# A change to a kernel

A Trainium2 kernel in raw Bass. Each change is traced through the code before it is run; then its result is given, and at the end why.

## The inputs

From the reference program:

~~~python
D_MODEL = 1024
BATCH = 1
SEQ = 256
DEPTH = 1
PLE_DIM = 256
D_POOL = 512
POOL_WINDOWS = (2, 4, 8, 16)
N_POOL_GROUPS = len(POOL_WINDOWS)
POOL_GROUP = D_POOL // N_POOL_GROUPS
D_ATTN = D_MODEL - D_POOL
N_HEADS = 8
HEAD_DIM = D_ATTN // N_HEADS
MOBA_BLOCK = 256
MOBA_TOPK = 3
Q_CHUNK = 32
NUM_BUCKETS = 32
MAX_DISTANCE = 128
D_FF = 2816
CONV_WIDTH = 3
EPS = 1e-6
D_IN = D_POOL + 3 * D_ATTN
DEPTH_2 = 2
N_MEM = 256
N_MIXERS = 3
HEAD_DIM_2 = 64
MIX_HEADS = 12
MIX_WIDTH = MIX_HEADS * HEAD_DIM_2
XA_HEADS = 4
XA_WIDTH = XA_HEADS * HEAD_DIM_2
OUT_IN = MIX_WIDTH + XA_WIDTH
ROPE_THETA = 500000.0
ROT_DIM = HEAD_DIM_2 // 4
LN_EPS = 1e-5
RMS_EPS = 1e-6
DEEPNORM_ALPHA = (2.0 * DEPTH_2) ** 0.25
DEEPNORM_BETA = (8.0 * DEPTH_2) ** -0.25
NSA_KV_HEADS = 4
NSA_GROUP = MIX_HEADS // NSA_KV_HEADS
NSA_KV_WIDTH = NSA_KV_HEADS * HEAD_DIM_2
CMP_LEN = 32
CMP_STRIDE = 16
CMP_HIDDEN = 128
SEL_BLOCK = 64
SEL_TOPK = 16
WINDOW = 512
NSA_QBLOCK = 32
MLA_Q_RANK = 256
def setup_inputs(seed=0):
    out = dict(first_inputs(seed))
    for name, value in second_inputs(seed + 1).items():
        if name != "x":
            out[name + "_2"] = value
    return out
def setup_inputs(seed=0):
    import zlib
    import numpy as np
    out = dict(_drawn_inputs(seed))
    spreads = {}
    factors = {'conv_b': 3.584,
     'nsa_cmp_pe_2': 6.227,
     'mla_q_norm_2': 8.0,
     'mla_kv_norm_2': 8.0,
     'moe_b_grp_2': 6.314,
     'moe_b_exp_2': 8.0}
    for name, (base, spread) in spreads.items():
        noise = np.random.default_rng([zlib.crc32(name.encode()), seed]).standard_normal(out[name].shape)
        drawn = base * np.exp(spread * noise) if base else spread * noise
        out[name] = __import__('jax').numpy.asarray(drawn.astype(out[name].dtype))
    for name, factor in factors.items():
        out[name] = (out[name] * factor).astype(out[name].dtype)
    return out
~~~

## The kernel

This version passes the check below. Parts that the changes do not touch are left out, as marked.

~~~python
from contextlib import ExitStack
import numpy as np
import concourse.bass as bass
from concourse import mybir
F32 = mybir.dt.float32
F32R = mybir.dt.float32r
I32 = mybir.dt.int32
ALU = mybir.AluOpType
ACT = mybir.ActivationFunctionType
AX = mybir.AxisListType
T, D = 256, 1024
KC = 8
BIG = 1.0e30
# ... lines 14 to 17 left out
NCMP = 15
# ... lines 19 to 28 left out
def constants():
    ident = np.eye(128, dtype=np.float32)
    p = np.arange(128)[:, None]
    s = np.arange(256)[None, :]
    causal = np.where(s - 128 <= p, 0.0, BIG).astype(np.float32)
# ... lines 34 to 46 left out
    inv = np.concatenate([
        np.float32(500000.0) ** (-np.arange(0, 16, 2, dtype=np.float32) / np.float32(16)),
        np.float32(10000.0) ** (-np.arange(0, 32, 2, dtype=np.float32) / np.float32(32)),
    ]).astype(np.float32)
    end = np.arange(NCMP) * 16 + 31
    t = np.arange(256)
    cok = (end[None, :] <= t[:, None]).astype(np.float32).reshape(2, 128, NCMP).transpose(1, 0, 2)
    rank = np.array([4.0, 3.0, 2.0, 1.0], np.float32)
# ... lines 55 to 65 stand in the diff
for _p in range(1, 8):
    BLOCKS += [("g", _p), ("d", _p - 1), ("u", _p)]
BLOCKS.append(("d", 7))
NHALF = 15
# ... lines 70 to 75 stand in the diff
        for i in range(n):
            b = banks[i % len(banks)]
# ... lines 78 to 90 stand in the diff
        return self.full_sem[b], f + 1
    def sem_full(self, stage, i):
        return self.full_sem[self.at[stage, i][0]]
    def sem_empty(self, stage, i):
        return self.evac_sem[self.at[stage, i][0]]
    def empty(self, stage, i):
        b, _, d = self.at[stage, i]
        return self.evac_sem[b], d + 1
# ... lines 99 to 103 left out
class Own:
    def __init__(self, sem):
        self.sem, self.n = sem, 0
    def step(self, ins):
        self.n += 1
        ins.then_inc(self.sem, 1)
class Tally:
    def __init__(self):
        self.n = 0
    def next(self):
        self.n += 1
        return self.n
def build(nc, ins, out, const, onehot, scratch):
    ctx = ExitStack()
    with ctx:
        def sb(name, shape, dt=F32):
# ... lines 120 to 127 stand in the diff
        s_cast, s_cut, s_pc = sem("s_cast"), sem("s_cut"), sem("s_pc")
        s_hi = sem("s_hi")
        s_act, s_dve = sem("s_act"), sem("s_dve")
        s_sq, s_ssq = sem("s_sq"), sem("s_ssq")
# ... lines 132 to 137 stand in the diff
        s_mix = sem("s_mix")
        s_s, s_mx, s_ex, s_nm, s_pv = (sem(f"s_{n}") for n in ("s", "mx", "ex", "nm", "pv"))
        s_cv1, s_cv2, s_gl, s_h2h, s_h2 = (sem(f"s_{n}") for n in ("cv1", "cv2", "gl", "h2h", "h2"))
        s_gm = sem("s_gm")
        s_kcz, s_rope, s_sgt, s_kcm, s_hid, s_kcr, s_cse, s_csx, s_pcn = (
            sem(f"s_{n}") for n in ("kcz", "rope", "sgt", "kcm", "hid", "kcr", "cse", "csx", "pcn"))
        s_msq, s_mnorm, s_mrope, s_qr, s_kp = (sem(f"s_{n}") for n in ("msq", "mnorm", "mrope", "qr", "kp"))
        s_sel, s_gx, s_gw, s_gate, s_most, s_pos, s_join = (
            sem(f"s_{n}") for n in ("sel", "gx", "gw", "gate", "most", "pos", "join"))
        MOE = ("wf", "ga", "tf", "wb", "sc", "xa", "sl", "y0", "ht", "ba", "xb", "hm", "y1", "bb", "pl", "pg",
               "uf", "ua", "uv", "gh", "mo", "dn")
        s_m = [{n: sem(f"s_{n}{i}") for n in MOE} for i in range(2)]
        psum = [ctx.enter_context(nc.psum_tensor(f"ps{i}", [128, 512], F32)) for i in range(8)]
        B = Banks(psum, [sem(f"s_full{i}") for i in range(8)], [sem(f"s_evac{i}") for i in range(8)])
        slots = []
# ... lines 153 to 159 left out
        with ExitStack() as same:
            hTr, yTr = (same.enter_context(nc.sbuf_tensor(n, [128, KC, T], F32R)) for n in ("hTr", "yTr"))
# ... lines 162 to 164 left out
        cst = sb("cst", [128, C_ALL])
        colv = sb("colv", [128, 112])
        gains = [sb(f"gain{i}", [128, D]) for i in range(2)]
# ... lines 168 to 173 left out
        small = sb("small", [128, 1600])
        mkT = sb("mkT", [128, 2, 2, T])
        mv = sb("mv", [128, 2, 2, T])
# ... lines 177 to 179 left out
        ident = cst[:, C_ID:C_ID + 128]
        mask = cst[:, C_MASK:C_MASK + 256]
        cok = cst[:, C_COK:C_COK + 30].rearrange("p (t n) -> p t n", t=2)
# ... lines 183 to 194 left out
        mem = ar(2 * D).rearrange("p (t d) -> p t d", t=2)
        memT = ar(KC * T).rearrange("p (c t) -> p c t", c=KC)
# ... lines 197 to 201 left out
        rb = ar(384)
        pes = ar(128)
        btab = ar(8 * 256).rearrange("p (h s) -> p h s", h=8)
# ... lines 205 to 228 left out
        halves = [slots[i][:, h * 2048:h * 2048 + 2048] for i in (1, 0) for h in range(2)]
# ... lines 230 to 251 left out
        sq, rstd = sm(8), sm(4)
# ... lines 253 to 274 left out
        hid = sm(120).rearrange("p (k n) -> p k n", k=2)
        kcB = sm(180).rearrange("p (a c q n) -> p a c q n", a=2, c=3, q=2)
# ... lines 277 to 283 stand in the diff
        pin = zf[:, 6 * T:8 * T].rearrange("p (t d) -> p t d", t=2)
        def cols(w, kc, n0, n):
            return (lambda a: a[:, 0:kc * n].rearrange("p (c n) -> p c n", c=kc),
                    w[:, n0:n0 + n].rearrange("(c p) n -> p c n", p=128))
        w_in, w_up, w_down, w_n = ins["w_in"][0], ins["w_up"][0], ins["w_down"][0], ins["nsa_w_in_2"][0]
        w_m, w_kv, w_o2 = ins["mla_w_in_2"][0], ins["mem_w_kv_2"], ins["w_out_2"]
        units, piece, name_of = [], [], {}
        def unit(name, parts, m=0, n=0):
            u = len(units)
            name_of[name] = u
            before = units[u - 3]["parts_so_far"] if u >= 3 else 0
            units.append(dict(parts=parts, parts_so_far=before + len(parts), pieces=(len(piece), len(piece) + n)))
            for j in range(n):
# ... lines 297 to 309 stand in the diff
                            for gv in range(2)], 1024, 4)
        for u in range(6):
            n = min(4, NJ - 4 * u)
            unit(f"dn{u}", [(lambda a, n=n: a[:, 0:n * 1024].rearrange("p (c n) -> p c n", c=n),
# ... lines 314 to 331 left out
        def slot_of(name):
            return slots[name_of[name] % 3]
        def loaded(name):
            u = name_of[name]
            return s_w[u % 3], 16 * units[u]["parts_so_far"]
        def first_piece(name):
            return units[name_of[name]]["pieces"][0]
# ... lines 339 to 353 left out
        def block_done(kind, p):
            return 2 * BLOCKS.index((kind, p)) + 2
# ... lines 356 to 374 stand in the diff
        B.plan("dn", 4, [4, 5, 6, 7], own=False)
        B.work("ple", 4)
        B.work("x2", 4)
        B.work("pg", 4, own=False)
        B.work("x3", 4)
# ... lines 380 to 384 left out
        for stage, n in (("qt", 3), ("kt", 1), ("cs", 2), ("ks", 3), ("kw", 3), ("xq", 1), ("pt", 6)):
# ... lines 386 to 388 left out
        def moe_tiles(i):
# ... lines 390 to 394 left out
            settled[f"moe{i}"] = list(B.drains)
# ... lines 396 to 399 left out
        for stage, n in (("xq2", 1), ("cq", 1), ("ck", 1)):
# ... lines 401 to 410 left out
        def pair_jobs(heads, make, p0=0):
# ... lines 412 to 421 left out
        def moba(h, t):
            w = 128 * (t + 1)
            r, c = 64 * (h % 2), h // 2
            bt = btab[:, h, 128:256] if t == 0 else btab[:, h, :]
            return dict(S=[(qT[r:r + 64, c, t * 128:t * 128 + 128], kT[r:r + 64, c, 0:w], w, bt, None)],
                        v=[[vt[:, s, h * 64:h * 64 + 64] for s in range(2)]])
        def nsa(h, t):
            mk, w = msk(t)
            r, c, kv = 64 * (h % 2), h // 2, h // 3
            q = qT2[r:r + 64, c, t * 128:t * 128 + 128]
            return dict(
                S=[(q, ksT[r:r + 64, kv + 1 - h % 2, 0:w], w, mk, sgt[:, t, 3 * h + 1:3 * h + 2]),
# ... lines 434 to 437 left out
        def mla(h, t):
            mk, w = msk(t)
# ... lines 440 to 450 left out
        for jobs in attn:
            for j in jobs:
                j.update(J=count, q0=tiles[-1], todo=[(q, s) for q, sp in enumerate(j["S"]) for s in range(sp[2] // 128)])
                j["scale"] = [sp[4] for sp in j["S"]]
                tiles.append(tiles[-1] + len(j["S"]))
# ... lines 456 to 462 stand in the diff
                    return B.full(*stage_of[name])
                return s_cut, units[name_of[name]]["pieces"][1]
            names = list(name_of)
            def load(name, wait=True):
                u = name_of[name]
                if wait and u >= 3:
# ... lines 469 to 476 stand in the diff
                               ("mla_kv_norm_2", 1), ("conv_w", 66), ("conv_b", 22)):
                src = ins[name]
# ... lines 479 to 482 left out
                e.dma_start(rows[at:at + view, :], src).then_inc(s_early, 16)
                at += view
            e.dma_start(relx[0:32, :], ins["rel_bias"]).then_inc(s_early, 16)
            e.dma_start(oh[0:33, :], onehot).then_inc(s_early, 16)
            for k in range(2):
                e.dma_start(pes[16 * k:16 * k + 16, :],
                            ins["nsa_cmp_pe_2"][0, k].rearrange("(c q) d -> c (q d)", q=2)).then_inc(s_early, 16)
            pcol = ins["positions_2"].rearrange("a t -> t a")
            for t in range(2):
                e.dma_start(posi[:, t:t + 1], pcol[t * 128:t * 128 + 128, :]).then_inc(s_early, 16)
# ... lines 493 to 499 stand in the diff
                e.dma_start(wge[:, i, :, 4:20], ins["moe_w_exp_2"][i].rearrange("(c p) n -> p c n", p=128)).then_inc(s_small, 16)
                e.dma_start(bge[:, i, 0:4], ins["moe_b_grp_2"][i].partition_broadcast(128)).then_inc(s_small, 16)
# ... lines 502 to 513 stand in the diff
                c = src.shape[1]
                dst = halves[n % NHALF].rearrange("p (c n) -> p c n", c=c)
                e.dma_start(dst, src).then_inc(s_wh[n % NHALF], 16)
            def expert_loads(i, held, after):
# ... lines 518 to 542 left out
                with e.Else():
                    for n in range(NHALF, 96):
                        kind, p = BLOCKS[(n - NHALF) // 4]
# ... lines 546 to 558 left out
            for t in range(2):
                e.wait_ge(s_x[t], 7)
                e.dma_start(out[0, t * 128:t * 128 + 128, :], x[:, t, :]).then_inc(s_out, 16)
            e.wait_ge(s_out, 32)
        def tensor_program(e):
            def claim(stage, i):
                sem_, n = B.free(stage, i)
                if n:
                    e.wait_ge(sem_, n)
                return B.ap(stage, i)
            def await_empty(*stages):
                for stage in stages:
                    for sem_, n in B.all_empty(stage):
                        e.wait_ge(sem_, n)
            def turn_row(stage, i0, t, src):
                for c in range(2):
                    bk = claim(stage, i0 + c)
                    for q in range(4):
                        kc = 4 * c + q
                        ins_ = e.transpose(bk[:, q * 128:q * 128 + 128], src[:, t, kc * 128:kc * 128 + 128], ident)
                    ins_.then_inc(B.sem_full(stage, i0 + c))
            def turn_cols(stage, src, c0, chunks, step=128):
                for c in range(0, chunks, 2):
                    bk = claim(stage, c // 2)
                    m = min(2, chunks - c)
                    for q in range(2 * m):
# ... lines 585 to 593 stand in the diff
                        ins_ = e.matmul(bk[:, q * 256:q * 256 + 256], wv[:, k, q * 128:q * 128 + 128], memT[:, k, :],
                                        start=(k == 0), stop=(k == KC - 1))
# ... lines 596 to 608 stand in the diff
                return ins_
            def cut(p):
                e.wait_ge(s_cut, p + 1)
                return [a[:, 0:piece[p][2]] for a in pieces[p % 4]]
# ... lines 613 to 633 left out
            def pairs(c, h):
# ... lines 635 to 645 left out
            def attention(a):
# ... lines 647 to 650 left out
                for u in range(n + 3):
                    if u < n:
# ... lines 653 to 659 left out
                        for q in range(len(two[0]["S"])):
                            for j in two:
                                lq, kk, w, mk, gt = j["S"][q]
# ... lines 663 to 665 left out
                    if 2 <= u <= n + 1:
                        for i in (2 * u - 4, 2 * u - 3):
                            j = jobs[i]
                            bk = claim(f"t{a}", i)
                            e.wait_ge(s_nm, j["J"] + 1)
                            for o, (q, s) in enumerate(j["todo"]):
# ... lines 672 to 677 stand in the diff
                        if t == 0:
                            claim(f"o{a}", two[0]["pair"])
                        ob = B.ap(f"o{a}", two[0]["pair"])
                        for i in (2 * u - 6, 2 * u - 5):
                            e.wait_ge(*B.empty(f"t{a}", i))
# ... lines 683 to 690 left out
            e.wait_ge(s_cst, 16)
            for t in range(2):
                e.wait_ge(s_z, t + 1)
                turn_row("h1", 2 * t, t, z)
            await_empty("h1")
            h1 = (hTr, yTr)
            feat3("u", 0, h1, 512, pairs, first_piece("in0"))
            e.wait_ge(s_early, 16 * 14)
            bk = claim("rows", 0)
            e.transpose(bk[:, 0:NROWS], rows[0:NROWS, :], ident[0:NROWS, 0:NROWS]).then_inc(B.sem_full("rows", 0))
            bk = claim("rb", 0)
            e.wait_ge(s_relx, 1)
            e.matmul(bk[0:8, 0:384], relx[0:33, :], oh[0:33, :], start=True, stop=True).then_inc(B.sem_full("rb", 0))
# ... lines 704 to 716 stand in the diff
                bk = claim("mix", g)
                e.wait_ge(s_mix, g + 1)
# ... lines 719 to 736 stand in the diff
            e.wait_ge(s_p, 16)
            bk = claim("p", 0)
            for q in range(4):
                ins_ = e.transpose(bk[:, q * 128:q * 128 + 128], pin[:, q % 2, (q // 2) * 128:(q // 2) * 128 + 128], ident)
            ins_.then_inc(B.sem_full("p", 0))
# ... lines 742 to 757 left out
            e.wait_ge(*loaded("ple"))
            await_empty("p")
            wv = slot_of("ple")[:, 0:2048].rearrange("p (c n) -> p c n", c=2)
            for o in range(4):
# ... lines 762 to 766 left out
                ins_.then_inc(B.sem_full("ple", o))
# ... lines 768 to 791 left out
            for kv in range(2):
                wv = slot_of("cmp")[:, kv * 2048:kv * 2048 + 2048].rearrange("p (c h) -> p c h", c=16)
# ... lines 794 to 948 left out
            def many_tokens(i, s):
# ... lines 950 to 966 left out
                for ex in range(16):
# ... lines 968 to 977 left out
                    for f in range(4):
# ... lines 979 to 982 left out
                        for gv in range(2):
                            for c in range(KC):
                                wv = half_view("gu"[gv], p, ee, c // 4)
# ... lines 986 to 1012 left out
            def project(n):
                part, kind = n // 2, n % 2
# ... lines 1015 to 1024 left out
            def turn_heads(n):
                part, kind = n // 2, n % 2
# ... lines 1027 to 1051 left out
        def vector_program(e):
            own, root, hi, job_tile = Own(s_dve), Tally(), Tally(), Tally()
            def settle():
                e.wait_ge(s_dve, own.n)
            def evac(stage, i, dst, src, scale=None, full=None):
                e.wait_ge(*(full or B.full(stage, i)))
                if scale is None:
                    e.tensor_copy(dst, src).then_inc(B.sem_empty(stage, i))
                else:
                    e.tensor_scalar(dst, src, scale, None, ALU.mult).then_inc(B.sem_empty(stage, i))
            def low(stage, i, dst, src, high, scale=None):
                e.wait_ge(s_hi, hi.next())
# ... lines 1064 to 1068 left out
            def cut(p0, p1):
                for p in range(p0, p1):
                    u, j, m = piece[p]
                    phi, plo = pieces[p % 4]
                    e.wait_ge(s_cast, p + 1)
                    e.tensor_tensor(plo[:, 0:m], slots[u % 3][:, j * m:j * m + m], phi[:, 0:m].bitcast(F32),
                                    ALU.subtract).then_inc(s_cut)
            def inverse_root(dst, src, eps, scale):
                e.tensor_scalar(dst, src, scale, eps, ALU.mult, ALU.add).then_inc(s_var)
                e.wait_ge(s_rstd, root.next())
            def turned_low(stage, i0, t, dst):
                for c in range(2):
                    at = (slice(None), slice(4 * c, 4 * c + 4), slice(t * 128, t * 128 + 128))
                    low(stage, i0 + c, dst[1][at], B.ap(stage, i0 + c)[:, :].rearrange("p (c t) -> p c t", c=4), dst[0][at])
# ... lines 1083 to 1089 stand in the diff
                e.wait_ge(s_ssq, squares)
                own.step(e.tensor_reduce(sq[:, 4 + t:5 + t], ss4[:, t, :], AX.X, ALU.add))
                settle()
                inverse_root(rstd[:, 2 + t:3 + t], sq[:, 4 + t:5 + t], 1e-6, 1.0 / D)
                e.wait_ge(s_g[1], 16 * gain_loads)
# ... lines 1095 to 1097 left out
                e.tensor_tensor(x[:, t, :], x[:, t, :], z[:, t, :], ALU.add).then_inc(s_x[t])
            def add_stats(stage, i, t, hf, full):
                half = slice(hf * 512, hf * 512 + 512)
                e.wait_ge(*full)
                e.scalar_tensor_tensor(z[:, t, half], x[:, t, half], ALPHA, B.ap(stage, i)[:, :],
                                       ALU.mult, ALU.add).then_inc(B.sem_empty(stage, i))
                e.wait_ge(*B.empty(stage, i))
                own.step(e.bn_stats(st[:, t, hf, :], z[:, t, half]))
            def layer_norm(t, gain_loads):
                settle()
                own.step(e.bn_aggr(mvv[:, t, :], st[:, t, :, :].rearrange("p h s -> p (h s)")))
                settle()
# ... lines 1110 to 1116 stand in the diff
                    own.step(e.tensor_tensor(z[:, t, :], z[:, t, :], gains[0][:, :], ALU.mult))
                    settle()
                    e.wait_ge(s_g[1], 16 * gain_loads)
                    e.tensor_tensor(x[:, t, :], z[:, t, :], gains[1][:, :], ALU.add).then_inc(s_x[t])
# ... lines 1121 to 1134 left out
            def attention(a, out_dst):
                jobs = attn[a]
                n = len(jobs) // 2
                for u in range(n + 4):
# ... lines 1139 to 1172 left out
                    if 2 <= u <= n + 1:
                        i = 2 * u - 3
                        J, w = jobs[i]["J"], 128 * len(jobs[i]["todo"])
                        e.wait_ge(*B.full(f"t{a}", i))
                        if J >= 4:
                            e.wait_ge(s_pv, J - 3)
                        e.tensor_copy(Tr[J % 4][:, 0:w], B.ap(f"t{a}", i)[:, 0:w]).then_inc(B.sem_empty(f"t{a}", i))
# ... lines 1180 to 1191 stand in the diff
                e.wait_ge(s_early, 16 * 14)
                e.tensor_copy(posf[:, 0:2], posi[:, 0:2])
                own.step(e.tensor_copy(posf[0:NCMP, 2:3], posi[0:NCMP, 2:3]))
                settle()
                e.wait_ge(s_cst, 16)
# ... lines 1197 to 1216 left out
            for n, (stage, dst) in enumerate((("u", uT), ("q", qT), ("k", kT))):
# ... lines 1218 to 1221 left out
                if stage == "u":
                    evac("rows", 0, colv[:, 0:NROWS], B.ap("rows", 0)[:, 0:NROWS])
                    evac("rb", 0, rb[0:8, :], B.ap("rb", 0)[0:8, 0:384])
# ... lines 1225 to 1230 stand in the diff
            own.step(e.tensor_scalar(cbias, cok, -1.0, BIG, ALU.add, ALU.mult))
# ... lines 1232 to 1240 stand in the diff
                low("mix", g, hTr[:, g, :], B.ap("mix", g)[:, 0:256], yTr[:, g, :], colv[:, PSC + g:PSC + g + 1])
            p0 = first_piece("out0")
            cut(p0 + 4, p0 + 8)
            for t in range(2):
                evac("out", t, z[:, t, 0:512], B.ap("out", t)[:, :], None, used(p0 + 3, t))
# ... lines 1246 to 1260 stand in the diff
                for sh in (1, 2):
                    for j in (2 * u, 2 * u + 1):
# ... lines 1263 to 1292 left out
            for o in range(4):
                t, hf = o // 2, o % 2
                half = slice(hf * 512, hf * 512 + 512)
# ... lines 1296 to 1530 left out
            def project(n):
                part, kind = n // 2, n % 2
# ... lines 1533 to 1543 left out
            def turned_heads(n):
                part, kind = n // 2, n % 2
# ... lines 1546 to 1557 left out
        def scalar_program(e):
# ... lines 1559 to 1561 left out
            def evac(stage, i, dst, src, scale=None, full=None):
                e.wait_ge(*(full or B.full(stage, i)))
                if scale is None:
                    e.copy(dst, src).then_inc(B.sem_empty(stage, i))
                else:
                    e.mul(dst, src, scale).then_inc(B.sem_empty(stage, i))
            def high(stage, i, dst, src, scale=None, full=None):
                e.wait_ge(*(full or B.full(stage, i)))
# ... lines 1570 to 1573 left out
            def turned_high(stage, i0, t, dst):
                for c in range(2):
                    at = (slice(None), slice(4 * c, 4 * c + 4), slice(t * 128, t * 128 + 128))
                    high(stage, i0 + c, dst[at], B.ap(stage, i0 + c)[:, :].rearrange("p (c t) -> p c t", c=4))
# ... lines 1578 to 1584 stand in the diff
                    e.copy(pieces[p % 4][0][:, 0:m], slots[u % 3][:, j * m:j * m + m]).then_inc(s_cast)
            def row_squares(t):
                e.activation(z[:, t, :], x[:, t, :], ACT.Square, accum_out=sq[:, t:t + 1]).then_inc(s_sq)
            def half_squares(stage, i, t, hf):
                n = squares.next()
                e.wait_ge(*B.empty(stage, i))
# ... lines 1591 to 1594 left out
            def attention(a, out_dst):
                jobs = attn[a]
                n = len(jobs) // 2
                for u in range(n + 4):
                    if u < n:
                        ms = mrs[jobs[2 * u]["J"] // 2 % 2]
                        for i in (2 * u, 2 * u + 1):
# ... lines 1602 to 1604 left out
                            if u >= 2:
                                e.wait_ge(*B.full(f"t{a}", i - 4))
                            if J >= 4:
                                e.wait_ge(s_nm, J - 3)
                            for q, (lq, kk, w, mk, gt) in enumerate(j["S"]):
                                c, m = slice(q * 256, q * 256 + w), j["half"] * nq + q
                                e.wait_ge(s_mx, j["q0"] + q + 1)
# ... lines 1612 to 1617 stand in the diff
                        e.wait_ge(*B.full(f"t{a}", i))
# ... lines 1619 to 1621 left out
                    if 3 <= u <= n + 2 and jobs[2 * u - 5]["t"]:
# ... lines 1623 to 1641 stand in the diff
            e.wait_ge(s_angle, 1)
            e.activation(trig, trig, ACT.Sin).then_inc(s_trig)
            attention(0, 4)
            e.wait_ge(*B.empty("rows", 0))
            for g in range(4):
                high("mix", g, yTr[:, g, :], B.ap("mix", g)[:, 0:256], colv[:, PSC + g:PSC + g + 1])
            p0 = first_piece("out0")
            cast(p0 + 4, p0 + 8)
            for t in range(2):
# ... lines 1651 to 1668 stand in the diff
                for c, j in enumerate((2 * u, 2 * u + 1)):
# ... lines 1670 to 1672 left out
                    e.activation(cbs[j % 3], B.ap("up", j)[:, 0:256], ACT.Identity, bias=colv[:, CB + j:CB + j + 1],
# ... lines 1674 to 1679 left out
                for j in (2 * u, 2 * u + 1):
                    e.wait_ge(*B.empty("up", j))
# ... lines 1682 to 1826 left out
            def project(n):
                part, kind = n // 2, n % 2
                qk = qks[kind][part % 2]
                if part == 2:
                    e.wait_ge(*B.full(f"mt{n - 4}", 1))
# ... lines 1832 to 1834 left out
                for t in range(2):
                    e.wait_ge(*B.full(f"mp{n}", t))
# ... lines 1837 to 1839 left out
            def turned_heads(n):
                part, kind = n // 2, n % 2
# ... lines 1842 to 1854 left out
        def pool_program(e):
            root = Tally()
            def gain(i, row):
                e.dma_start(gains[i][:, :], row.partition_broadcast(128)).then_inc(s_g[i], 16)
            def inverse_root(dst):
                e.wait_ge(s_var, root.next())
                e.drain()
# ... lines 1862 to 1880 stand in the diff
            for sem_, n in B.all_empty("u"):
# ... lines 1882 to 1902 left out
            e.wait_ge(s_z, 4)
# ... lines 1904 to 1920 left out
            for hf in range(2):
                half = slice(hf * 512, hf * 512 + 512)
# ... lines 1923 to 2025 left out
def kernel(**inputs):
# ... lines 2027 to 2032 left out
    def give(name, a):
        arrays[name] = a
        return nc.dram_tensor(name, a.shape, _mybir.dt.from_np(a.dtype), kind="ExternalInput").ap()
    for name in _INS:
# ... lines 2037 to 2043 stand in the diff
    return r.results[0]["out"]
~~~

## The check

Each version is built for the chip and then run in the instruction-level simulator with its race detector on. The run must end, and the outputs must be finite and agree with the reference within bounds. A version can fail by a data race, a semaphore race, a deadlock, NaN or inf, wrong values, a read of memory that it has not written, or a refusal by the build. The simulator fills memory that was never written with NaN and refuses most reads of bytes that still belong to an earlier tile.

## Change 1, to the kernel above

~~~diff
--- before.py
+++ after.py
@@ -55,11 +55,11 @@
     row = np.concatenate([inv, cnt.reshape(-1), rank])
     row = np.broadcast_to(row, (128, row.size))
     return np.ascontiguousarray(np.concatenate(
-        [ident, causal, np.ascontiguousarray(cok).reshape(128, 30), row, ident[::-1],
+        [ident, causal, np.ascontiguousarray(cok).reshape(128, 30), row,
          (p < np.arange(128)[None, :]).astype(np.float32), np.ones((128, 128), np.float32),
          np.broadcast_to(np.arange(CAP, dtype=np.float32) - 1000.0, (128, CAP)),
          np.concatenate([np.eye(CAP)] * 2)], axis=1), np.float32), onehot
-C_ID, C_MASK, C_COK, C_INV, C_CNT, C_RANK, C_FLIP, C_UP, C_ONE, C_IOTA = 0, 128, 384, 414, 438, 502, 506, 634, 762, 890
+C_ID, C_MASK, C_COK, C_INV, C_CNT, C_RANK, C_UP, C_ONE, C_IOTA = 0, 128, 384, 414, 438, 502, 506, 634, 762
 C_TWO = C_IOTA + CAP
 C_ALL = C_TWO + CAP
 BLOCKS = [("g", 0), ("u", 0)]
@@ -70,6 +70,7 @@
 class Banks:
     def __init__(self, psum, full, evac):
         self.psum, self.full_sem, self.evac_sem = psum, full, evac
+        self.half, self.turn_side = {}, 0
         self.fills, self.drains, self.at, self.turn, self.size = [0] * 8, [0] * 8, {}, 0, {}
     def plan(self, stage, n, banks, own=True):
         self.size[stage] = n
@@ -78,13 +79,29 @@
             self.at[stage, i] = (b, self.fills[b], self.drains[b])
             self.fills[b] += own
             self.drains[b] += 1
+    def halves(self, stage, n, b, own=True):
+        self.size[stage] = n
+        for i in range(n):
+            self.at[stage, i] = (b, self.fills[b], self.drains[b])
+            self.half[stage, i] = (i % 2, self.drains[b] - (i > 0))
+            self.fills[b] += own
+            self.drains[b] += 1
     def work(self, stage, n, own=True):
         self.plan(stage, n, [(self.turn + i) % 4 for i in range(4)], own)
         self.turn = (self.turn + n) % 4
+    def side(self, stage, n):
+        self.plan(stage, n, [4 + (self.turn_side + i) % 4 for i in range(4)])
+        self.turn_side = (self.turn_side + n) % 4
     def ap(self, stage, i):
-        return self.psum[self.at[stage, i][0]]
+        bank = self.psum[self.at[stage, i][0]]
+        if (stage, i) in self.half:
+            h = self.half[stage, i][0]
+            return bank[:, h * 256:h * 256 + 256]
+        return bank
     def free(self, stage, i):
         b, _, d = self.at[stage, i]
+        if (stage, i) in self.half:
+            d = self.half[stage, i][1]
         return self.evac_sem[b], d
     def full(self, stage, i):
         b, f, _ = self.at[stage, i]
@@ -120,8 +137,9 @@
             return ctx.enter_context(nc.sbuf_tensor(name, shape, dt))
         def sem(name):
             return ctx.enter_context(nc.semaphore(name))
-        s_cst, s_mem, s_xin, s_early, s_small, s_bias, s_p, s_out = (
-            sem(f"s_{n}") for n in ("cst", "mem", "xin", "early", "small", "bias", "p", "out"))
+        s_cst, s_mem, s_early, s_small, s_bias, s_p, s_out = (
+            sem(f"s_{n}") for n in ("cst", "mem", "early", "small", "bias", "p", "out"))
+        s_xin = [sem(f"s_xin{t}") for t in range(2)]
         s_w = [sem(f"s_w{i}") for i in range(3)]
         s_wh = [sem(f"s_wh{i}") for i in range(NHALF)]
         s_g = [sem(f"s_g{i}") for i in range(2)]
@@ -132,6 +150,8 @@
         s_var, s_rstd = sem("s_var"), sem("s_rstd")
         s_z = sem("s_z")
         s_x = [sem(f"s_x{t}") for t in range(2)]
+        s_gain = sem("s_gain")
+        s_first = sem("s_first")
         s_zg = sem("s_zg")
         s_relx, s_angle, s_trig = (
             sem(f"s_{n}") for n in ("relx", "angle", "trig"))
@@ -277,7 +297,6 @@
         cms = sm(48).rearrange("p (q h) -> p q h", q=4)
         sqm = sm(4).rearrange("p (n t) -> p n t", n=2)
         rsm = sm(4).rearrange("p (n t) -> p n t", n=2)
-        zb = z[:, :, :].rearrange("p t d -> p (t d)").rearrange("p (h s) -> p h s", h=8)
         zf = z[:, :, :].rearrange("p t d -> p (t d)")
         cbs = [zf[:, i * T:i * T + T] for i in range(3)]
         gbs = [zf[:, (3 + i) * T:(3 + i) * T + T] for i in range(3)]
@@ -297,13 +316,20 @@
                 piece.append((u, j, m))
         def by_cols(name, w, n0, n):
             unit(name, [cols(w, KC, n0, n)], 2 * n, KC // 2)
-        for c in range(4):
+        def half_k(w, h, n):
+            return (lambda a: a[:, h * 4 * n:(h + 1) * 4 * n].rearrange("p (c n) -> p c n", c=4),
+                    w[h * 512:h * 512 + 512, 0:n].rearrange("(c p) n -> p c n", p=128))
+        def memory_units(i):
+            unit(f"mk{i}", [cols(w_kv[i], KC, 0, 256)])
+            unit(f"mv{i}", [cols(w_kv[i], KC, 256, 256)])
+        first_half = half_k(w_in, 0, 512)
+        unit("in0", [half_k(w_in, 1, 512)], 1024, 4)
+        for c in range(1, 4):
             by_cols(f"in{c}", w_in, c * 512, 512)
+        memory_units(0)
         for c in range(2):
             by_cols(f"out{c}", ins["w_out"][0], c * 512, 512)
-        for i in range(2):
-            unit(f"mk{i}", [cols(w_kv[i], KC, 0, 256)])
-            unit(f"mv{i}", [cols(w_kv[i], KC, 256, 256)])
+        memory_units(1)
         for u in range(NJ // 2):
             unit(f"up{u}", [(lambda a, gv=gv: a[:, 0:4096].rearrange("p (c n) -> p c n", c=8)[:, :, gv * 256:gv * 256 + 256],
                              w_up[:, gv * DFF + u * 256:gv * DFF + u * 256 + 256].rearrange("(c p) n -> p c n", p=128))
@@ -356,19 +382,23 @@
         B.work("h1", 4)
         B.work("u", 2, own=False)
         for stage in ("rows", "rb", "pe"):
-            B.work(stage, 1)
+            B.side(stage, 1)
         for stage in ("q", "k", "v"):
             B.work(stage, 2, own=False)
-        B.work("bt", 4)
+        B.side("memT", 4)
         settled = {}
         def attention_tiles(a, jobs, pairs):
             settled[a] = list(B.drains)
             B.plan(f"t{a}", jobs, [4, 5])
-            B.plan(f"o{a}", pairs, [6, 7], own=False)
+            if a:
+                B.plan(f"o{a}", pairs, [6, 7], own=False)
+            else:
+                B.halves(f"o{a}", pairs, 6, own=False)
+                B.halves("kv0", 4, 7)
         attention_tiles(0, 16, 4)
         B.work("mix", 4)
         B.work("out", 4, own=False)
-        for stage, n in (("memT", 4), ("mk0", 1), ("h2a", 2), ("mv0", 2), ("h2b", 2), ("mk1", 1), ("mv1", 2)):
+        for stage, n in (("mk1", 1), ("h2a", 2), ("mv1", 2), ("h2b", 2)):
             B.work(stage, n)
         B.work("up", NJ, own=False)
         B.work("p", 1)
@@ -456,7 +486,7 @@
                 count += 1
         Pr, Tr = [Pb[0], Pb[1], Pb[2], Lb[0]], [Tb[0], Tb[1], Tb[2], Lb[1]]
         def sync_program(e):
-            stage_of = {"mk0": ("mk0", 0), "mv0": ("mv0", 1), "mk1": ("mk1", 0), "mv1": ("mv1", 1), "ple": ("ple", 3),
+            stage_of = {"mk0": ("kv0", 1), "mv0": ("kv0", 3), "mk1": ("mk1", 0), "mv1": ("mv1", 1), "ple": ("ple", 3),
                         "cmp": ("ch1", 0), "uq": ("mp4", 1), "ukv": ("mp5", 1)}
             def consumed(name):
                 if name in stage_of:
@@ -469,8 +499,11 @@
                     e.wait_ge(*consumed(names[u - 3]))
                 for dst, src in units[u]["parts"]:
                     e.dma_start(dst(slots[u % 3]), src).then_inc(s_w[u % 3], 16)
-            e.dma_start(x[:, :, :], ins["x"][0].rearrange("(t p) d -> p t d", p=128)).then_inc(s_xin, 16)
+            e.dma_start(x[:, 0, :], ins["x"][0, 0:128, :]).then_inc(s_xin[0], 16)
+            e.dma_start(gains[0][:, :], ins["g_mix_pre"][0].partition_broadcast(128)).then_inc(s_gain, 16)
+            e.dma_start(x[:, 1, :], ins["x"][0, 128:256, :]).then_inc(s_xin[1], 16)
             e.dma_start(cst[:, :], const).then_inc(s_cst, 16)
+            e.dma_start(first_half[0](slots[0]), first_half[1]).then_inc(s_first, 16)
             load("in0")
             at = 0
             for name, view in (("g_mix_pre", 8), ("g_ffn_pre", 8), ("pool_scale", 4), ("mla_q_norm_2", 2),
@@ -493,7 +526,7 @@
             e.dma_start(posi[0:NCMP, 2:3], pcol[31:256:16, :], allow_slow_non_contiguous=True).then_inc(s_early, 16)
             load("in1")
             e.dma_start(mem, ins["mem_2"][0].rearrange("(t p) d -> p t d", p=128)).then_inc(s_mem, 16)
-            for name in ("in2", "in3", "out0"):
+            for name in ("in2", "in3", "mk0"):
                 load(name)
             for i in range(2):
                 e.dma_start(wge[:, i, :, 0:4], ins["moe_w_grp_2"][i].rearrange("(c p) n -> p c n", p=128)).then_inc(s_small, 16)
@@ -502,12 +535,12 @@
                 e.dma_start(bge[:, i, 4:20], ins["moe_b_exp_2"][i].partition_broadcast(128)).then_inc(s_small, 16)
                 e.dma_start(w2c[:, i, :], ins["nsa_cmp_w2_2"][0, i]).then_inc(s_small, 16)
             e.dma_start(wpool, ins["w_pool"][0].rearrange("g c d -> c g d")).then_inc(s_small, 16)
-            for name in names[names.index("out1"):names.index("up0") + 1]:
+            for name in names[names.index("mv0"):names.index("up2") + 1]:
                 load(name)
             e.wait_ge(*B.full("h2a", 1))
             e.wait_ge(*B.full("h2b", 1))
             e.dma_start(pin, ins["p"][0, 0].rearrange("(t p) d -> p t d", p=128)).then_inc(s_p, 16)
-            for name in names[names.index("up1"):names.index("oa1") + 1]:
+            for name in names[names.index("up3"):names.index("oa1") + 1]:
                 load(name)
             def expert_half(i, n):
                 src = half_source(i, n)
@@ -585,9 +618,11 @@
                         cc = c0 + (c + q // 2) * step
                         ins_ = e.transpose(bk[:, q * 128:q * 128 + 128], src[:, q % 2, cc:cc + 128], ident)
                     ins_.then_inc(B.sem_full(stage, c // 2))
+            def memory_weights(name):
+                return slot_of(name)[:, 0:KC * 256].rearrange("p (c n) -> p c n", c=KC)
             def mem_k(i):
                 e.wait_ge(*loaded(f"mk{i}"))
-                wv = slot_of(f"mk{i}")[:, 0:KC * 256].rearrange("p (c n) -> p c n", c=KC)
+                wv = memory_weights(f"mk{i}")
                 bk = claim(f"mk{i}", 0)
                 for q in range(2):
                     for k in range(KC):
@@ -596,13 +631,28 @@
                 ins_.then_inc(B.sem_full(f"mk{i}", 0))
             def mem_v(i):
                 e.wait_ge(*loaded(f"mv{i}"))
-                wv = slot_of(f"mv{i}")[:, 0:KC * 256].rearrange("p (c n) -> p c n", c=KC)
+                wv = memory_weights(f"mv{i}")
                 for t in range(2):
                     bk = claim(f"mv{i}", t)
                     for k in range(KC):
                         ins_ = e.matmul(bk[:, 0:256], memT[:, k, t * 128:t * 128 + 128], wv[:, k, :],
                                         start=(k == 0), stop=(k == KC - 1))
                     ins_.then_inc(B.sem_full(f"mv{i}", t))
+            def memory_beside(u):
+                i = u // 2
+                if u % 2 == 0:
+                    claim("kv0", i)
+                    if u % 4 == 0:
+                        e.wait_ge(*loaded("mv0" if i else "mk0"))
+                bk = B.ap("kv0", i)
+                for k in range(4 * (u % 2), 4 * (u % 2) + 4):
+                    if i < 2:
+                        l, r = memory_weights("mk0")[:, k, i * 128:i * 128 + 128], memT[:, k, :]
+                    else:
+                        l, r = memT[:, k, (i - 2) * 128:(i - 1) * 128], memory_weights("mv0")[:, k, :]
+                    ins_ = e.matmul(bk, l, r, start=(k == 0), stop=(k == KC - 1))
+                if u % 2:
+                    ins_.then_inc(B.sem_full("kv0", i))
             def three(o, l, r, first, last, group=False):
                 for i, (a, b) in enumerate(((0, 0), (0, 1), (1, 0))):
                     ins_ = e.matmul(o, l[a], r[b], start=first and i == 0, stop=last and i == 2, skip_group_check=group)
@@ -672,6 +722,8 @@
                                 c = q * 256 + s * 128
                                 ins_ = e.transpose(bk[:, o * 128:o * 128 + 128], Pr[j["J"] % 4][:, c:c + 128], ident)
                             ins_.then_inc(B.sem_full(f"t{a}", i))
+                    if a == 0 and u < 8:
+                        memory_beside(u)
                     if u >= 3:
                         two = jobs[2 * u - 6:2 * u - 4]
                         t = two[0]["t"]
@@ -704,13 +756,12 @@
             bk = claim("pe", 0)
             e.transpose(bk[:, 0:32], pes[0:32, :], ident[0:32, 0:32]).then_inc(B.sem_full("pe", 0))
             feat3("q", 0, h1, 512, pairs, first_piece("in1"))
+            e.wait_ge(s_mem, 16)
+            for t in range(2):
+                turn_row("memT", 2 * t, t, mem)
             feat3("k", 0, h1, 512, pairs, first_piece("in2"))
             tok3("v", 0, h1, 512, first_piece("in3"))
-            e.wait_ge(s_bias, 16 * 9)
-            for c in range(4):
-                bk = claim("bt", c)
-                e.matmul(bk[:, :], cst[:, C_FLIP:C_FLIP + 128], zb[:, 2 * c:2 * c + 2, :],
-                         start=True, stop=True).then_inc(B.sem_full("bt", c))
+            await_empty("memT")
             attention(0)
             e.wait_ge(s_small, 16 * 11)
             for g in range(4):
@@ -719,18 +770,12 @@
                 e.matmul(bk[:, 0:256], wpool[:, g, :], uT[:, g, :], start=True, stop=True).then_inc(B.sem_full("mix", g))
             await_empty("o0", "mix")
             out_proj("out", (yTr, hTr), first_piece("out0"))
-            e.wait_ge(s_mem, 16)
-            for t in range(2):
-                turn_row("memT", 2 * t, t, mem)
-            await_empty("memT")
-            mem_k(0)
+            mem_k(1)
             e.wait_ge(s_z, 3)
             turn_row("h2a", 0, 0, z)
-            mem_v(0)
+            mem_v(1)
             e.wait_ge(s_z, 4)
             turn_row("h2b", 0, 1, z)
-            mem_k(1)
-            mem_v(1)
             await_empty("h2a", "h2b")
             for u in range(NJ // 2):
                 feat3("up", 2 * u, h1, 512, lambda c, h: h * 256 + c * 128, first_piece(f"up{u}"))
@@ -1083,7 +1128,7 @@
             def normed(t, gain_loads, squares):
                 e.wait_ge(s_sq, squares)
                 inverse_root(rstd[:, t:t + 1], sq[:, t:t + 1], 1e-6, 1.0 / D)
-                e.wait_ge(s_g[0], 16 * gain_loads)
+                e.wait_ge(s_g[0], 16 * (gain_loads - 1))
                 e.scalar_tensor_tensor(z[:, t, :], x[:, t, :], rstd[:, t:t + 1], gains[0][:, :], ALU.mult,
                                        ALU.mult).then_inc(s_z)
             def add_normed(t, gain_loads, squares):
@@ -1110,7 +1155,7 @@
                 inverse_root(rstd[:, t:t + 1], mvv[:, t, 1:2], 1e-5, 1.0)
                 own.step(e.tensor_scalar(z[:, t, :], z[:, t, :], mvv[:, t, 0:1], rstd[:, t:t + 1], ALU.subtract, ALU.mult))
                 settle()
-                e.wait_ge(s_g[0], 16 * gain_loads)
+                e.wait_ge(s_g[0], 16 * (gain_loads - 1))
                 if t == 0:
                     e.tensor_tensor(z[:, t, :], z[:, t, :], gains[0][:, :], ALU.mult).then_inc(s_zg)
                 else:
@@ -1180,12 +1225,19 @@
                     if 3 <= u <= n + 2 and jobs[2 * u - 5]["t"]:
                         p = jobs[2 * u - 5]["pair"]
                         low(f"o{a}", p, hTr[:, out_dst + p, :], B.ap(f"o{a}", p)[:, 0:256], yTr[:, out_dst + p, :])
-            e.wait_ge(s_xin, 16)
-            for t in range(2):
-                normed(t, 1, t + 1)
-            for t in range(2):
-                turned_low("h1", 2 * t, t, (hTr, yTr))
-            cut(0, 4)
+            for t in range(2):
+                e.wait_ge(s_sq, t + 1)
+                e.tensor_scalar(rstd[:, t:t + 1], sq[:, t:t + 1], 1.0 / D, 1e-6, ALU.mult, ALU.add).then_inc(s_var)
+            e.wait_ge(s_gain, 16)
+            for t in range(2):
+                e.wait_ge(s_xin[t], 16)
+                e.wait_ge(s_rstd, root.next())
+                e.scalar_tensor_tensor(z[:, t, :], x[:, t, :], rstd[:, t:t + 1], gains[0][:, :], ALU.mult,
+                                       ALU.mult).then_inc(s_z)
+            turned_low("h1", 0, 0, (hTr, yTr))
+            cut(0, 1)
+            turned_low("h1", 2, 1, (hTr, yTr))
+            cut(1, 4)
             def angles():
                 own.step(e.memset(posf, 0.0))
                 settle()
@@ -1225,6 +1277,9 @@
                     evac("pe", 0, peT, B.ap("pe", 0)[:, 0:32])
                     angles()
                 elif stage == "q":
+                    for t in range(2):
+                        evac("memT", 2 * t + 1, memT[:, 4:8, t * 128:t * 128 + 128],
+                             B.ap("memT", 2 * t + 1)[:, :].rearrange("p (c t) -> p c t", c=4))
                     own.step(reduced(0, 0.25))
                 else:
                     reduced(1, 0.0).then_inc(s_angle)
@@ -1232,9 +1287,7 @@
             p0 = first_piece("in3")
             cut(p0 + 4, p0 + 8)
             evac("v", 1, vt[:, 1, :], B.ap("v", 1)[:, :], None, used(p0 + 3, 1))
-            for c in range(4):
-                evac("bt", c, btab[:, 2 * c:2 * c + 2, :], B.ap("bt", c)[:, :].rearrange("p (h s) -> p h s", h=2))
-            e.wait_ge(*B.empty("bt", 3))
+            e.wait_ge(s_bias, 32)
             attention(0, 4)
             e.wait_ge(*B.empty("rows", 0))
             for g in range(4):
@@ -1246,15 +1299,13 @@
             for t in range(2):
                 evac("out", 2 + t, z[:, t, 512:1024], B.ap("out", 2 + t)[:, :], None, (s_pc, 2 * p0 + (16 if t else 9)))
                 add_normed(t, 1, 3 + t)
-                evac("memT", 2 * t + 1, memT[:, 4:8, t * 128:t * 128 + 128],
-                     B.ap("memT", 2 * t + 1)[:, :].rearrange("p (c t) -> p c t", c=4))
                 normed(t, 2, 3 + t)
             turned_low("h2a", 0, 0, (hTr, yTr))
-            evac("mv0", 0, mv[:, 0, 0, :], B.ap("mv0", 0)[:, 0:256])
+            p0 = first_piece("up0")
+            cut(p0, p0 + 2)
+            evac("mv1", 0, mv[:, 1, 0, :], B.ap("mv1", 0)[:, 0:256])
             turned_low("h2b", 0, 1, (hTr, yTr))
-            p0 = first_piece("up0")
-            cut(p0, p0 + 4)
-            evac("mv1", 0, mv[:, 1, 0, :], B.ap("mv1", 0)[:, 0:256])
+            cut(p0 + 2, p0 + 4)
             for u in range(NJ // 2):
                 p0 = first_piece(f"up{u}")
                 cut(p0 + 4, p0 + 8)
@@ -1578,7 +1629,9 @@
             def cast(p0, p1):
                 for p in range(p0, p1):
                     u, j, m = piece[p]
-                    if j == 0:
+                    if p == 0:
+                        e.wait_ge(s_first, 16)
+                    elif j == (0 if u else 2):
                         e.wait_ge(s_w[u % 3], 16 * units[u]["parts_so_far"])
                     if p >= 4:
                         e.wait_ge(s_pc, 2 * (p - 4) + 2)
@@ -1612,6 +1665,9 @@
                                 src = psum[2 * (u % 2) + j["half"]] if mk is None else P
                                 e.activation(P[:, c], src[:, c], ACT.Exp, bias=ms[:, 0, m:m + 1], scale=-1.0,
                                              accum_out=ms[:, 1, m:m + 1]).then_inc(s_ex)
+                    if a == 0 and u in (2, 4, 6, 8):
+                        i = u // 2 - 1
+                        evac("kv0", i, mkT[:, 0, i, :] if i < 2 else mv[:, 0, i - 2, :], B.ap("kv0", i))
                     if 2 <= u <= n + 1:
                         i = 2 * u - 4
                         J, w = jobs[i]["J"], 128 * len(jobs[i]["todo"])
@@ -1623,19 +1679,22 @@
                         p = jobs[2 * u - 5]["pair"]
                         high(f"o{a}", p, yTr[:, out_dst + p, :], B.ap(f"o{a}", p)[:, 0:256], None,
                              (s_pv, jobs[2 * u - 5]["J"] + 1))
-            e.wait_ge(s_xin, 16)
-            for t in range(2):
+            for t in range(2):
+                e.wait_ge(s_xin[t], 16)
                 row_squares(t)
-            def mem_k(i):
-                evac(f"mk{i}", 0, mkT[:, i, :, :], B.ap(f"mk{i}", 0)[:, :].rearrange("p (c t) -> p c t", c=2))
-            for t in range(2):
-                turned_high("h1", 2 * t, t, hTr)
-            cast(0, 4)
+            turned_high("h1", 0, 0, hTr)
+            cast(0, 1)
+            turned_high("h1", 2, 1, hTr)
+            cast(1, 4)
             for n, (stage, dst) in enumerate((("u", uT), ("q", qT), ("k", kT))):
                 p0 = first_piece(f"in{n}")
                 cast(p0 + 4, p0 + 8)
                 evac(stage, 0, dst[:, 0:2, :], B.ap(stage, 0)[:, :].rearrange("p (c t) -> p c t", c=2),
                      -0.125 if stage == "q" else None, used(p0 + 3, 0))
+                if stage == "q":
+                    for t in range(2):
+                        evac("memT", 2 * t, memT[:, 0:4, t * 128:t * 128 + 128],
+                             B.ap("memT", 2 * t)[:, :].rearrange("p (c t) -> p c t", c=4))
             p0 = first_piece("in3")
             cast(p0 + 4, p0 + 8)
             evac("v", 0, vt[:, 0, :], B.ap("v", 0)[:, :], None, used(p0 + 3, 0))
@@ -1651,18 +1710,15 @@
                 half_squares("out", t, t, 0)
             for t in range(2):
                 half_squares("out", 2 + t, t, 1)
-                evac("memT", 2 * t, memT[:, 0:4, t * 128:t * 128 + 128],
-                     B.ap("memT", 2 * t)[:, :].rearrange("p (c t) -> p c t", c=4))
                 e.wait_ge(s_x[t], 1)
                 row_squares(t)
-            mem_k(0)
+            p0 = first_piece("up0")
+            cast(p0, p0 + 2)
+            evac("mk1", 0, mkT[:, 1, :, :], B.ap("mk1", 0)[:, :].rearrange("p (c t) -> p c t", c=2))
             turned_high("h2a", 0, 0, hTr)
-            evac("mv0", 1, mv[:, 0, 1, :], B.ap("mv0", 1)[:, 0:256])
+            cast(p0 + 2, p0 + 4)
+            evac("mv1", 1, mv[:, 1, 1, :], B.ap("mv1", 1)[:, 0:256])
             turned_high("h2b", 0, 1, hTr)
-            p0 = first_piece("up0")
-            cast(p0, p0 + 4)
-            mem_k(1)
-            evac("mv1", 1, mv[:, 1, 1, :], B.ap("mv1", 1)[:, 0:256])
             for u in range(NJ // 2):
                 p0 = first_piece(f"up{u}")
                 cast(p0 + 4, p0 + 8)
@@ -1862,19 +1918,16 @@
                 e.tensor_tensor(dst, dst, half_pow[:, 0:dst.shape[-1]], ALU.pow).then_inc(s_rstd)
             e.drain()
             e.memset(half_pow, -0.5)
-            gain(0, ins["g_mix_pre"][0])
             for t in range(2):
                 inverse_root(rstd[:, t:t + 1])
             e.wait_ge(s_early, 16 * 14)
             e.drain()
             e.memset(relx[32:33, :], 1.0).then_inc(s_relx)
             e.wait_ge(*B.empty("rb", 0))
-            e.dma_start(scratch, rb[0:8, :]).then_inc(s_bias, 16)
+            e.dma_start(scratch, rb[0:8, :].unsqueeze(1).broadcast_to([8, 128, 384])).then_inc(s_bias, 16)
             e.wait_ge(s_bias, 16)
-            e.wait_ge(*B.full("h1", 3))
-            for h in range(8):
-                src = bass.AP(scratch.tensor, scratch.offset + h * 384, [[1, 128], [1, 256]])
-                e.dma_start(zb[:, h, :], src).then_inc(s_bias, 16)
+            e.dma_start(btab, bass.AP(scratch.tensor, scratch.offset + 127,
+                                      [[383, 128], [128 * 384, 8], [1, 256]])).then_inc(s_bias, 16)
             gain(1, ins["g_mix_post"][0])
             e.wait_ge(s_z, 2)
             gain(0, ins["g_ffn_pre"][0])
@@ -2037,7 +2090,7 @@
         args[name] = give(f"in_{name}", _np.ascontiguousarray(inputs[name]))
     cst, onehot = constants()
     cst_d, oh_d = give("const_rows", cst), give("const_onehot", onehot)
-    scratch = nc.dram_tensor("bias_rows", (8, 384), F32, kind="Internal").ap()
+    scratch = nc.dram_tensor("bias_rows", (8, 128, 384), F32, kind="Internal").ap()
     out = nc.dram_tensor("out", (1, T, D), F32, kind="ExternalOutput").ap()
     build(nc, args, out, cst_d, oh_d, scratch)
     r = _run(nc, [arrays], core_ids=[0])
~~~

### Trace

1. Hunks in order.
   - Constants drop the flip matrix; later offsets move down 128.
   - `Banks` gains `halves`, `side`, and half-aware `ap`/`free`.
   - Semaphores: `s_xin` becomes two; `s_gain` and `s_first` are new.
   - `zb` goes. `in0` is split into two half loads, and mk0/mv0 become units 4 and 5.
   - Plans: rows/rb/pe/memT move to banks 4-7, o0 to halves of bank 6, kv0 to halves of bank 7.
   - Sync: x in two loads, gain 0, first half, new load order.
   - Tensor: `memory_beside`, memT after q, no bt matmuls.
   - Vector/scalar: new starts, kv0 and memT evacuations, up0 casts split.
   - Pool: scratch broadcast, one DMA into `btab`. Scratch is (8,128,384).

2. Constants. With ident 0-127, causal 128-383, cok 384-413 and row 414-505, the next block starts at 506. `C_UP=506`, `C_ONE=634`, `C_IOTA=762` agree.

3. Can a cast read `in0` before it lands? Pieces are 1024 columns. The first half fills columns 0-2047 (pieces 0,1), the unit's part fills 2048-4095 (pieces 2,3). Cast p=0 waits `s_first` 16, and p=2 meets `j == (0 if u else 2)` and waits `s_w[0]` 16. p=1 follows p=0 on the queue that already waited. DVE's cut waits `s_cast`. Covered.

4. Slots by u%3: mk0 (u4) 1, mv0 (5) 2, out0 (6) 0, out1 (7) 1, mk1 (8) 2, mv1 (9) 0, up0 (10) 1, up1 (11) 2, up2 (12) 0. mk0 waits in1's cut (8), mv0 in2's (12), out0 in3's (16). Casting out0 pieces 16-19 follows cuts 12-15, so it cannot block its own load. out1 waits kv0 tile 1 full, after the last mk0 read at u=3. mk1 waits kv0 tile 3 full, after the last mv0 read at u=7. up0 waits out1's cut, up1 waits mk1 full, up2 waits mv1 tile 1 full. No cycle appears: none of those producers needs the later load.

5. Start of DVE. Two `tensor_scalar` raise `s_var` to 1 and 2, and Pool's two inverse roots answer with `s_rstd` 1 and 2, matching `root.next()`. Each pair uses its own rstd column. z is written only after `s_sq` 2, when both ACT squares that wrote z are done. gains[0] waits `s_gain`, x waits its own `s_xin[t]`. Pool's memset of `half_pow` is followed by the drain in `inverse_root`.

6. Gain counts. Pool's first gain(0) is gone, so `normed(t, 2, ...)` waits 16, the g_ffn_pre load. That load waits `s_z` 2, after both DVE reads. `layer_norm` is shifted by one in the same way.

7. Bias table: does the new read give the old values? Before, zb[p,h,s] was rb[h,p+s], and the flip gave rb[h,127-p+s]. Now the address is 127 + 383p + 49152h + s, which is copy p of head h (384p) at column 127-p+s, from 0 to 382. These are equal. Pool waits `s_bias` 16 between write and read, as the Trainium skill demands of a DMA that reads an earlier DMA's bytes; DVE waits 32 before attention. rb is evacuated first, by `B.empty("rb", 0)`. The DMA puts partitions in dim 0 of `btab`, 8x256 inside the row. z no longer serves, so the removed h1 wait guarded nothing left.

8. memT. `side` gives rows 4, rb 5, pe 6, memT 7,4,5,6. memT tiles 1-3 claim after those three evacuations, which DVE issues in the u stage, earlier than its memT copies. ACT and DVE copy memT after q; PE runs `await_empty("memT")` before attention. The mem load is issued after in1 and guarded by `s_mem`. The arena's omitted lines 197-201 do not show an overlap, so nothing is inferred from them.

9. kv0 counts on bank 7: memT tile 0 leaves one drain. Claims for i=0..3 wait evac values 1, 1, 2, 3; drains arrive as 2, 3, 4, 5. i=2 reuses half 0 after drain 2, which is i=0's own. i=3 waits 3, i=1's own. o0 on bank 6, with 2 earlier drains (pe and memT tile 3): claims 2, 2, 3, 4. Same half, same guard. Full thresholds are 2..5 on `s_full7`, in PE order.

10. kv0 work. u=0 and u=1 run k 0-3 and 4-7 for tile 0; u=1 signals full. ACT drains at its u=2; PE needs that drain at u=4, so no circle. At u=7 tile 3 signals and ACT drains at u=8, within its 12 trips. Shapes: 128x256 into a 256-column half, then into `mkT[:, 0, i, :]` or `mv[:, 0, i - 2, :]`; both match what mem_k and mem_v stored. A `start` in one half clears the bank's written bits, but the other half's group has ended: tile i-1 is complete before tile i begins, and pairs follow each other likewise.

11. Do the halves collide? At u=2 PE may write half 1 of bank 7 while ACT reads half 0; the claim waits only the drain before. The same holds for o0: pair 1 at u=5 against ACT/DVE reading pair 0. No bytes are shared, so no data are lost by overlap. The Trainium skill says that on silicon different engines on one bank and quadrant collide even at disjoint columns. That hazard is real. Whether the simulator's detector reports it at disjoint bytes is not settled by the changed lines. The attention code places S tiles at `q * 256` of one bank with per-tile waits `j["q0"] + q + 1`, which points to a finer granularity than the bank, though the S matmul lines themselves are left out. This step stays open as a risk.

12. The h2 stretch: PE issues mk1, h2a, mv1, h2b on banks t, t+1, t+2, t+3, t, t+1, t+2. mv1 tile 1 waits mk1's drain, which ACT issues after cast(24,26); that cast waits up0's load (out1 cut) and pieces 20-21 consumed, both done in `out_proj`. h2b waits h2a's drains. DVE cuts 24-25 after the h2a lows, and ACT casts them before. No circle.

13. Later reads of mkT/mv layer 0: PE claims bank 7 again for later stages, whose drain count includes kv0's ACT copies. Ordered.

14. Weighing. Counts, addresses and load order all close. The riskiest new access is PE writing one half of bank 7 or 6 beside a read of the other; reuse of the same half is closed by `self.half[stage, i] = (i % 2, self.drains[b] - (i > 0))`. If the detector counts banks, it fails there as a data race; otherwise a pass is expected.

Verdict before the run: it passes the check (chance of passing: 64 in 100).

### Result

The version failed with a data race.

~~~text
PsumBankConflict: PSUM bank conflict (core 0): Activation READ(ps7) and the earlier PE WRITE(ps7) both use PSUM bank 7, partitions 0-31, and nothing orders them: the earlier instruction is PE instruction #391 and engine Activation is only synchronized with PE instructions through #387.
Prior Instruction I-1359 :  PE Matmult out=[dt.float32@ps7_set+256:[[512, 128], [1, 256]]] in=[dt.float32@arena_set+2816:[[12360, 128], [1, 256]], dt.float32@w1_set+896:[[4096, 128], [1, 128]]] start_tensor_calc=False stop_tensor_calc=False tile_size=(128, 128) tile_position=(0, 0) 
Current Instruction I-12099 : ACT TensorCopy wait:S[s_full7]>=2 out=[dt.float32@mkT_set:[[1024, 128], [1, 256]]] in=[dt.float32@ps7_set:[[512, 128], [1, 256]]]  update:S[s_evac7]++1
~~~

## Trying a fix

Step 11 names this fault: the message's PE write at `ps7_set+256` is kv0 tile 1 (k=3, `w1_set+896`), the ACT read on `s_full7` >= 2 is tile 0. The detector counts banks. Each half's claim must await the previous tile's drain, on bank 6 too.

~~~diff
--- before.py
+++ after.py
@@ -84,5 +84,5 @@
         for i in range(n):
             self.at[stage, i] = (b, self.fills[b], self.drains[b])
-            self.half[stage, i] = (i % 2, self.drains[b] - (i > 0))
+            self.half[stage, i] = (i % 2, self.drains[b])
             self.fills[b] += own
             self.drains[b] += 1
~~~

Claims on bank 7 now wait evac values 1, 2, 3, 4, and on bank 6 2, 3, 4, 5, so no half is written beside a read of the other. The new risk is a circle: PE at u=2i needs ACT's kv0 drain of the same trip. ACT needs only scores and transposes that PE issues before `memory_beside`. Pair claims at u=5 need drains of u=4. Left-out lines or a later hidden fault remain the main doubt. Chance of passing: 77 in 100.

The patched version passed the check.

The run confirms that awaiting the previous tile's drain closes the conflict on bank 7; the patched version was not run on a chip. It cures the fault: the engines are now ordered. Bank 6's share was not tested alone. The patch gives up filling one half while the other is read. "ACT needs only scores and transposes" is false: the printed ACT lines also wait `s_mx` and `s_nm`, and `s_pv` in earlier trips.

## Why change 1 failed

The rule comes from both the message and the PSUM page of the Trainium skill: two engines must be ordered on a bank and partition quadrant, not on bytes. Before the change, `o0` alternated over whole banks and the memory tiles had a whole bank each, so every claim waited for all earlier drains of its bank.

A chip is exposed too: the page measured a TensorE write against a ScalarE read at disjoint columns raising `PSUM_COLLISION` on every execute of two overlapping streams, mostly with wrong data read. This kernel on a chip: not run.

The trace in hindsight. Step 11 found the place, then wrote "No bytes are shared, so no data are lost by overlap". The PSUM page says the opposite for colliding readers, disjoint columns included. The result answers step 14's "If the detector counts banks": two accesses that share no bytes were reported.

The inference from `q * 256` S tiles was unsound: the quoted wait `j["q0"] + q + 1` is on `s_mx`, and shows nothing about PE writing beside a reader.

Step 9's claims of 1, 1, 2, 3 were right and already showed the missing edge: tile 1 claims at 1 while tile 0 drains at 2. "Same half, same guard" asked only about reuse of bytes.

The same gap on bank 6 (claims 2, 2, 3, 4; pair 1 beside pair 0's readers) was seen in step 11. The patched version closes it with the same line, since both plans go through `halves`.

To carry over. When a change splits one PSUM bank into column halves to double-buffer between TensorE and a reading engine, check that each claim waits for the drain of the tile in the other half too. Disjoint columns in one bank and quadrant still conflict, in this checker and by the PSUM page on the chip. By that page the rule holds for any two of TensorE, ScalarE and VectorE, two readers included; accesses in different quadrants of one bank may overlap.
